# A change to a kernel

A Trainium2 kernel in raw Bass. Each change is traced through the code before it is run; then its result is given, and at the end why.

## The inputs

From the reference program:

~~~python
D_MODEL = 1024
BATCH = 1
SEQ = 256
DEPTH = 1
FOX_HEADS = 8
FOX_HEAD_DIM = 128
FOX_WIDTH = FOX_HEADS * FOX_HEAD_DIM
FOX_BLOCK = 128
GDN_HEADS = 8
GDN_HEAD_K = 128
GDN_HEAD_V = 128
GDN_K_WIDTH = GDN_HEADS * GDN_HEAD_K
GDN_V_WIDTH = GDN_HEADS * GDN_HEAD_V
GDN_CONV = 4
GDN_CONV_CH = 2 * GDN_K_WIDTH + GDN_V_WIDTH
GDN_CHUNK = 64
D_FF = 2816
FFN_CONV = 3
EPS = 1e-6
IN_SIZES = (FOX_WIDTH, FOX_WIDTH, FOX_WIDTH, FOX_HEADS,
            GDN_K_WIDTH, GDN_K_WIDTH, GDN_V_WIDTH, GDN_HEADS, GDN_HEADS, GDN_V_WIDTH,
            D_MODEL, D_MODEL)
D_IN = sum(IN_SIZES)
GRID_W = 64
NA_WIDTH = D_MODEL // 2
NA_HEADS = 8
NA_HEAD_DIM = NA_WIDTH // NA_HEADS
WIN_ROWS_MAX = 8
WIN_COLS = 16
POOL_WIDTH = D_MODEL - NA_WIDTH
POOL_WINDOWS = (2, 4, 8, 16)
POOL_GROUPS = len(POOL_WINDOWS)
POOL_GROUP_DIM = POOL_WIDTH // POOL_GROUPS
MIX_WIDTH = NA_WIDTH + POOL_WIDTH
IN_WIDTH = 3 * NA_WIDTH + POOL_WIDTH
D_FF_2 = -(-8 * D_MODEL // (3 * 256)) * 256
def setup_inputs(seed=0):
    out = dict(first_inputs(seed))
    for name, value in second_inputs(seed + 1).items():
        if name != "x":
            out[name + "_2"] = value
    return out
def setup_inputs(seed=0):
    import zlib
    import numpy as np
    out = dict(_drawn_inputs(seed))
    spreads = {}
    factors = {'gdn_norm': 2.929,
     'norm1_g_2': 4.546,
     'q_norm_g_2': 8.0,
     'k_norm_g_2': 8.0,
     'rpb_2': 19.992,
     'pool_scale_2': 5.232,
     'norm2_g_2': 12.524}
    for name, (base, spread) in spreads.items():
        noise = np.random.default_rng([zlib.crc32(name.encode()), seed]).standard_normal(out[name].shape)
        drawn = base * np.exp(spread * noise) if base else spread * noise
        out[name] = __import__('jax').numpy.asarray(drawn.astype(out[name].dtype))
    for name, factor in factors.items():
        out[name] = (out[name] * factor).astype(out[name].dtype)
    return out
~~~

## The kernel

This version passes the check below. Parts that the changes do not touch are left out, as marked.

~~~python
from contextlib import ExitStack
import numpy as np
import concourse.bass as bass
from concourse import mybir
F32 = mybir.dt.float32
F32R = mybir.dt.float32r
ALU = mybir.AluOpType
ACT = mybir.ActivationFunctionType
AX = mybir.AxisListType
P = 128
T = 256
TT = T // P
# ... lines 13 to 17 left out
FF = 2816
KF = FF // P
PW = 256
WIDE = 2 * PW
HALF = 4
# ... lines 23 to 25 left out
GRID = 64
GRID_ROWS = T // GRID
WIN_COLS = 16
# ... lines 29 to 40 left out
PARAMS = {}
# ... lines 42 to 48 left out
CONSTS = {}
# ... lines 50 to 54 left out
N_CONSTS = _at
GK, GQ, GV = 1, 0, 2
CONV_ORDER = [("k", 2), ("z", 0), ("k", 3), ("q", 0), ("z", 0), ("q", 1), ("q", 2), ("z", 1),
# ... lines 58 to 63 stand in the diff
        out.append((product, x, "fm" if fm else "tm", w, k0, kt, c0, PW))
    def add_wide(product, x, w, k0, kt, c0, apart=PW):
        out.append((product, x, "wide", w, k0, kt, c0, apart))
    for k in (0, HALF):
        for j in range(2):
            add(("k", j), "mix", True, "w_in", k, HALF, C_GK + j * PW)
    for i, (kind, j) in enumerate(CONV_ORDER):
# ... lines 71 to 97 left out
    for kind, j, c in (("qk2", 0, 0), ("qk2", 1, 1), ("u2", 0, 6), ("v2", 0, 4)):
        for k in (0, HALF):
            add_wide((kind, j), "norm1", "w_in_2", k, HALF, c * PW, 2 * PW if kind == "qk2" else PW)
    for k in (4, 0):
        for c in range(2):
            add_wide(("out2", c), "pooled" if k else "na", "w_out_2", k, HALF, c * WIDE)
    for k in (0, HALF):
        for s, w in enumerate(("w_gate_2", "w_up_2")):
            out.append((("up2", s, 0), "norm2", "hl", w, k, HALF, 0, PW))
# ... lines 107 to 126 stand in the diff
COPY_AT = {p: END[p[:2]] for p in SEQ} | {("k", 0): 4, ("k", 1): 5}
CONV_AT = {COPY_AT[p]: c for c, p in enumerate(CONVS)}
Z_AT = {COPY_AT[p]: p[1] for p in SEQ if p[0] == "z"}
CONV_BOTH = [c for c, p in enumerate(CONVS) if p not in (("k", 0), ("k", 1))]
SQUARED = [c for c, p in enumerate(CONVS) if p[0] != "v"]
# ... lines 132 to 134 left out
for _j in range(KF // 2):
    for _s in range(2):
        UP_AT.setdefault(END["up", _s, _j] if _j else END["up", 1, 0], []).append((_s, _j))
TAP_AT = {(END["up", s, j] + 2 if j else END["up", 1, 0] + 2 + s): (s, j) for s in range(2) for j in range(KF // 2)}
# ... lines 139 to 144 stand in the diff
        UP2_AT.setdefault(END["up2", _s, _j], []).append((_s, _j))
TAIL2_AT = {(END["up2", 1, j] + 1): j for j in range(KF // 2)}
RPB_AT = [END["up", 1, j] for j in (3, 4, 5, 6)]
MASK_AT = [END["up", 1, KF // 2 - 1] + 4 + i for i in range(HEADS)]
# ... lines 149 to 156 left out
def build(nc, a, out, scratch_a, scratch_x, scratch_c):
    ctx = ExitStack()
    with ctx:
        def sem(name):
            return ctx.enter_context(nc.semaphore(name))
        BASE, UNIT = 16512, 8192
        def at(name, shape, unit, dt=F32, skip=0):
            return nc.alloc_sbuf_tensor_at(name, shape, dt, offset=BASE + int(unit * UNIT) + skip)[:]
# ... lines 165 to 168 left out
        whi = [at(f"panel_hi{i}", [P, HALF * PW], 6 + i / 2, F32R) for i in range(4)]
        wlo = [at(f"panel_lo{i}", [P, HALF * PW], 8 + i / 2, F32R) for i in range(4)]
# ... lines 171 to 205 left out
        acth = at("act_hi", [P, KF, T], 11, F32R)
        actl = at("act_lo", [P, KF, T], 13.75, F32R)
# ... lines 208 to 211 left out
        f2_tanh = [at(f"f2_tanh{i}", [P, 2, T], 17, skip=2048 * i) for i in range(4)]
# ... lines 213 to 217 left out
        band = at("band", [P, 4, TT, T], 22)
        wpool = at("wpool", [P, 4, P], 23)
# ... lines 220 to 225 stand in the diff
        small_at = [BASE + 25 * UNIT]
        def small(name, shape, dt=F32, bytes_=4):
# ... lines 228 to 251 left out
        def C(name):
            lo, hi = CONSTS[name]
            return cst[:, lo:hi]
        def PR(name):
            lo, hi = PARAMS[name]
# ... lines 257 to 261 left out
        rsq, half_rsq = st[:, 120:124], st[:, 124:126]
# ... lines 263 to 281 left out
        def wide(i):
            return slice(i * WIDE, (i + 1) * WIDE)
# ... lines 284 to 318 left out
        s_x = [[sem(f"x_landed{m}_{c}") for c in range(2)] for m in range(TT)]
# ... lines 320 to 325 left out
        s_hi, s_lo, s_half = sem("half_hi_split"), sem("half_lo_split"), sem("half_multiplied")
# ... lines 327 to 361 left out
        s_rpb, s_band, s_wpool, s_gain = (sem(f"{n}_landed") for n in ("rpb", "band", "wpool", "gain_final"))
        s_rpb_masked = sem("rpb_masked")
        s_f_acc, s_f_taps, s_f_tanh, s_f_stt, s_f_mul, s_f_hi, s_f_lo = (
            sem(f"ffn_{n}") for n in ("copied", "taps", "tanh", "silu", "product", "hi", "lo"))
        s_n_sq, s_n_ss, s_n_ms, s_n_rs, s_n_tok = (sem(f"qk2_{n}") for n in ("squares", "sums", "means", "rsqrt",
                                                                            "normalised"))
        s_na_exp, s_na_rec, s_na_norm = (sem(f"na_{n}") for n in ("exp", "reciprocal", "normalised"))
# ... lines 369 to 374 stand in the diff
        rings = {"few": [0, 1], "conv": [4, 0, 1], "fox": [2, 3], "side": [4, 5, 6, 7], "gemm": [0, 1, 2, 3]}
        ring_at = dict.fromkeys(rings, 0)
        def bank_for(ring, key):
            n = rings[ring][ring_at[ring] % len(rings[ring])]
            ring_at[ring] += 1
            place[key] = (n, uses[n])
            uses[n] += 1
            return banks[n]
        def bank_of(key):
            return banks[place[key][0]]
        def room(key):
            n, use = place[key]
            return [(s_emptied[n], use)] if use else []
        def filled(key):
            return s_filled[place[key][0]], fill[key]
        def empties(key):
            return s_emptied[place[key][0]]
        def emptied(key):
            n, use = place[key]
            return s_emptied[n], use + 1
        def will_fill(key):
            n = place[key][0]
            times[n] += 1
            fill[key] = times[n]
            return s_filled[n]
        def product(key):
# ... lines 401 to 406 stand in the diff
            if key in CONVS and CONVS.index(key) in CONV_BOTH:
                return "conv"
            return "few" if END[key] <= END["gate_g", 1] else "gemm"
        def side(key):
            return bank_for("side", key)
# ... lines 412 to 415 left out
        weights = {"w_in": a["w_in"][0], "w_branch_fox": a["w_branch_fox"][0], "w_branch_gdn": a["w_branch_gdn"][0],
# ... lines 417 to 421 left out
        def panel_view(flat, how, k0, kt):
            n = WIDE if how == "wide" else PW
            return flat[:, k0 * n:(k0 + kt) * n].rearrange("p (k c) -> p k c", c=n)
        def raw_view(i, k0, kt):
            buf = raw_early[EARLY.index(i)] if i in EARLY else raw[i % 3]
            return panel_view(buf, PLAN[i][2], k0 + (HALF if i == 3 else 0), kt)
        def raw_landed(i):
# ... lines 429 to 434 stand in the diff
        X_OF = {"mix": (xhi, xlo), "ffn": (xhi, xlo), "norm1": (xhi, xlo), "norm2": (xhi, xlo), "yf": (yfh, yfl),
                "yg": (ygh, ygl), "y": (yh, yl), "act": (acth, actl), "act2": (acth, actl), "na": (mixh, mixl),
                "pooled": (mixh, mixl)}
        HALVES_OF = {"mix": x_halves, "norm2": x_halves}
        def x_ready(x, kx):
            j = kx // 2
            if x in ("mix", "ffn", "norm1", "norm2"):
                return emptied(("turn", x, j))
            if x == "yf":
                return emptied(("fox_y", 2 * j + 1))
            if x == "yg":
                return emptied(("yg", j))
            if x == "y":
                return emptied(("y_turn", j))
            if x == "act":
                return s_f_lo, j + 1
            if x == "act2":
                return s_g_lo, j + 1
            if x == "na":
                return emptied(("na_y", 2 * j + 1))
            return emptied(("pool_y", 2 * (j - 2) + 1))
        def load_key_bias(e, hh):
            e.dma_start(key_bias[:, 0:P], rows_of(0, hh, P)).then_inc(s_kb_in, 16)
            e.dma_start(key_bias[:, P:3 * P], rows_of(0, hh, T)).then_inc(s_kb_in, 16)
        def tensor_program(e):
# ... lines 460 to 467 stand in the diff
                targets = [(*key, 0), (*key, 1)] if two else [key]
                if first:
                    for target in targets:
                        bank_for(ring_of(key), target)
                xh, xl = X_OF[x]
                hi, lo = (panel_view(w[(n - 1) % 4], how, 0, kt) for w in (whi, wlo))
                for j, ks, landed in [(j, ks, landed) for ks, landed in
# ... lines 475 to 478 left out
                    js = slice(j * P, (j + 1) * P)
# ... lines 480 to 484 left out
                    for k in ks:
                        kx = kp + k0 + k
                        if x == "mix" and kx < HALF:
                            if ("1st", kx) not in waited:
                                waited.add(("1st", kx))
                                e.wait_ge(*emptied(("turn_1st", kx)))
                        elif (x, kx // 2) not in waited:
                            waited.add((x, kx // 2))
                            e.wait_ge(*x_ready(x, kx))
# ... lines 494 to 500 left out
                    if two and last and j == 0:
                        i_.then_inc(will_fill(targets[0]), 1)
                i_.then_inc(s_half, 1)
            def turn_x(x, j):
# ... lines 505 to 512 left out
                i_.then_inc(will_fill(key), 1)
            def turn_x_1st(f):
# ... lines 515 to 520 left out
                i_.then_inc(will_fill(key), 1)
            def turn_y(j):
# ... lines 523 to 531 left out
                i_.then_inc(will_fill(key), 1)
            def row_factor(x, order):
# ... lines 534 to 537 left out
                e.wait_ge(s_rms, order)
                for m in range(TT):
                    i_ = e.transpose(bank[:, m * P:(m + 1) * P], rsq[:, m:m + 1].broadcast_to([P, P]), ident)
                i_.then_inc(will_fill(key), 1)
            def conv_turn(c):
                key = ("conv_turn", c)
                b4 = units(side(key))
                src = conv_rows(c) if CONVS[c][0] == "k" else conv_tmp[SEQ.index(CONVS[c]) % 4]
# ... lines 546 to 551 left out
                i_.then_inc(will_fill(key), 1)
            def q_sums(c):
# ... lines 554 to 565 left out
                i_.then_inc(will_fill(key), 1)
# ... lines 567 to 667 left out
            def px_64(b):
                key = ("px", 2, b)
                bank = side(key)
                first, second = BLOCKS_64
# ... lines 672 to 677 left out
            def xp_64(b):
                key = ("xp", 2, b)
                bank = side(key)
                first, second = BLOCKS_64
# ... lines 682 to 828 left out
            def pool_out(g):
# ... lines 830 to 835 left out
                mm(bank[:, 0:T], wpool[:, g, :], poolT[:, g, :]).then_inc(will_fill(key), 1)
# ... lines 837 to 936 left out
        def scalar_program(e):
            def copy(o, i_, scale=1.0):
                return e.activation(o, i_, ACT.Copy, scale=scale)
            def split(n):
# ... lines 941 to 946 stand in the diff
                how = PLAN[i][2]
                copy(panel_view(whi[(n - 1) % 4], how, 0, kt), raw_view(i, k0, kt)).then_inc(s_hi, 1)
            def row_squares(sums, src, order):
                if order > 1:
                    e.wait_ge(s_sq_act, order - 1)
                e.activation(norm_junk[0][:, 0:src.shape[-1]], src[:, 0, :], ACT.Square,
                             accum_out=sums).then_inc(s_sq_act, 1)
# ... lines 954 to 972 left out
            def conv_low(c):
                p = CONVS[c]
                tmp_free(SEQ.index(p))
                for m in range(2):
                    e.wait_ge(*product_of(p, m))
# ... lines 978 to 1037 left out
            def z_tanh(j):
                for m in range(TT):
                    i_ = SEQ.index(("z", j, m))
                    tmp_free(i_)
                    e.wait_ge(*product_of(("z", j), m))
# ... lines 1043 to 1063 left out
            def px_64():
                first, second = BLOCKS_64
# ... lines 1066 to 1077 left out
            def fox_exp(hh):
                nm, sums = fox_stats(hh)
# ... lines 1080 to 1096 left out
            def gate(kind, c, dst):
                for m in range(TT):
                    e.wait_ge(*product_of((kind, c), m))
# ... lines 1100 to 1116 left out
            def ffn_hi(j):
                e.wait_ge(s_f_mul, j + 1)
                copy(acth[:, 2 * j:2 * j + 2, :], ff_tanh[j % 4]).then_inc(s_f_hi, 1)
            def by_token(kind, j):
                dst = {"qk2": qk2[:, j].rearrange("p t s c -> p t (s c)"), "u2": u2, "v2": v2}[kind]
                e.wait_ge(s_rms2, 3)
                for m in range(TT):
                    e.wait_ge(*product_of((kind, j), m))
# ... lines 1125 to 1131 left out
            def qk_turned(j, s_):
                e.wait_ge(s_gained[0], 1)
                e.wait_ge(s_gained[1], TT)
                e.wait_ge(*filled(("qk_turn", j, s_)))
                dst, gain = (k2T, "kg") if s_ else (q2T, "qg")
                copy(dst[:, 2 * j:2 * j + 2, :], pairs(bank_of(("qk_turn", j, s_))), PR(gain)) \
                    .then_inc(empties(("qk_turn", j, s_)), 1)
            def na_exp(hh):
                nm, sums = nst[:, hh, 0:2], nst[:, hh, 2:4]
# ... lines 1141 to 1157 left out
            def ffn2_low(s, j):
                if j >= 2:
                    e.wait_ge(s_g_mul, j - 1)
                for m in range(2):
                    e.wait_ge(*product_of(("up2", s, j), m))
                    copy(ff_acc[j % 2][s][:, m, :], bank_of(("up2", s, j, m))[:, T:2 * T]).then_inc(s_g_low, 1)
# ... lines 1164 to 1174 stand in the diff
            for c in range(2):
                e.wait_ge(s_x[0][c], 16)
                row_squares(x_sums[:, 0, c:c + 1], h[:, :, wide(c)], c + 1)
            e.wait_ge(s_raw_1st, 16)
            copy(panel_view(whi[0], "fm", 0, 2), raw_view(0, 0, 2)).then_inc(s_hi_1st, 1)
            e.wait_ge(*raw_landed(0))
            copy(panel_view(whi[0], "fm", 2, 2), raw_view(0, 2, 2)).then_inc(s_hi, 1)
# ... lines 1182 to 1194 left out
            for n in range(1, STEPS + 1):
# ... lines 1196 to 1362 left out
                if n - 3 in TAIL2_AT:
                    ffn2_hi(TAIL2_AT[n - 3])
                for s, j in UP2_AT.get(n, ()):
# ... lines 1366 to 1371 stand in the diff
        def vector_program(e):
            def split(n):
                if n > STEPS:
                    return
# ... lines 1376 to 1381 stand in the diff
            def row_squares(sums, src, order):
                if order > 1:
                    e.wait_ge(s_sq_dve, order - 1)
                e.tensor_tensor_reduce(norm_junk[1][:, 0:src.shape[-1]], src[:, 1, :], src[:, 1, :], 1.0, 0.0, ALU.mult,
                                       ALU.add, sums).then_inc(s_sq_dve, 1)
            def row_means(dst, sums, order, squares_done):
                e.wait_ge(s_sq_act, squares_done)
                e.wait_ge(s_sq_dve, squares_done)
                e.tensor_reduce(dst, sums, AX.X, ALU.add).then_inc(s_msum, 1)
                e.wait_ge(s_msum, order)
                e.tensor_scalar(rsq[:, 0:2], rsq[:, 0:2], 1.0 / D, EPS, ALU.mult, ALU.add).then_inc(s_mean, 1)
            def turn_x(x, j, gain, order):
                b3 = pairs(bank_of(("turn", x, j)))
                e.wait_ge(s_xhi, order)
# ... lines 1396 to 1562 left out
            def px_64():
                first, second = BLOCKS_64
# ... lines 1565 to 1568 left out
            def xp_64():
                first, second = BLOCKS_64
                for b in range(2):
                    dst = XT[first, units_8(b), second]
                    e.wait_ge(*filled(("xp", 2, b)))
                    e.tensor_tensor(dst, dst, bank_of(("xp", 2, b))[first].rearrange("p (u w) -> p u w", u=8),
                                    ALU.subtract).then_inc(empties(("xp", 2, b)), 1)
# ... lines 1576 to 1582 left out
            def fox_bias(hh):
                nm, _ = fox_stats(hh)
# ... lines 1585 to 1593 left out
            def fox_normalise(hh):
                _, sums = fox_stats(hh)
                pb = fox_p[hh % 3]
                e.wait_ge(s_fox_exp, hh + 1)
                e.reciprocal(sums, sums).then_inc(s_fox_rec, 1)
# ... lines 1599 to 1602 left out
            def fox_lo(hh):
                e.wait_ge(s_yf_hi, hh + 1)
                e.tensor_tensor(yfl[:, hh, :], bank_of(("fox_y", hh))[:, 0:T], yfh[:, hh, :].bitcast(F32),
                                ALU.subtract).then_inc(empties(("fox_y", hh)), 1)
            def branch(kind, c, gates, s_gate):
                for m in range(TT):
                    d = gates[:, m, wide(c)]
                    e.wait_ge(s_gate, TT * c + m + 1)
                    e.wait_ge(*product_of((kind, c), m))
                    e.tensor_tensor(d, bank_of((kind, c, m)), d, ALU.mult).then_inc(empties((kind, c, m)), 1)
            def mix_lo(j):
                e.wait_ge(s_y_hi, j + 1)
                e.tensor_tensor(yl[:, 2 * j:2 * j + 2, :], pairs(bank_of(("y_turn", j))),
                                yh[:, 2 * j:2 * j + 2, :].bitcast(F32), ALU.subtract).then_inc(empties(("y_turn", j)), 1)
            def add_to_h(kind, c):
                for m in range(TT):
                    e.wait_ge(*product_of((kind, c), m))
                    e.tensor_tensor(h[:, m, wide(c)], bank_of((kind, c, m)), h[:, m, wide(c)], ALU.add) \
                        .then_inc(empties((kind, c, m)), 1)
            def gained():
                e.wait_ge(s_gain, 16)
                for m in range(TT):
                    e.tensor_tensor(norm_gain[1][:, m, :], h[:, m, wide(1)], gain_final[:, wide(1)], ALU.mult) \
                        .then_inc(s_gained[1], 1)
            def add_to_gained(c):
                for m in range(TT):
                    e.wait_ge(*product_of(("out2", c), m))
# ... lines 1630 to 1638 stand in the diff
                                               ALU.add).then_inc(s_last_half, 1)
                        to = h[:, 1, 3 * PW:4 * PW]
                        e.scalar_tensor_tensor(to, bank_of(("down2", 1, 1))[:, PW:2 * PW], half_rsq[:, 1:2], to, ALU.mult,
                                               ALU.add).then_inc(empties(("down2", 1, 1)), 1)
                    else:
                        e.scalar_tensor_tensor(h[:, m, wide(c)], bank_of(("down2", c, m)), half_rsq[:, m:m + 1],
                                               h[:, m, wide(c)], ALU.mult, ALU.add).then_inc(empties(("down2", c, m)), 1)
# ... lines 1646 to 1667 left out
            def ffn_lo(j):
                e.wait_ge(s_f_hi, j + 1)
                e.tensor_tensor(actl[:, 2 * j:2 * j + 2, :], ff_tanh[j % 4], acth[:, 2 * j:2 * j + 2, :].bitcast(F32),
                                ALU.subtract).then_inc(s_f_lo, 1)
# ... lines 1672 to 1697 left out
            def na_normalise(hh):
                pb, sums = na_p[hh % 4], nst[:, hh, 2:4]
                e.wait_ge(s_na_exp, hh + 1)
                e.reciprocal(sums, sums).then_inc(s_na_rec, 1)
# ... lines 1702 to 1705 left out
            def na_lo(pair):
                e.wait_ge(s_na_hi, pair + 1)
                e.tensor_tensor(mixl[:, pair, :], bank_of(("na_y", pair))[:, 0:T],
                                mixh[:, pair, :].bitcast(F32), ALU.subtract).then_inc(empties(("na_y", pair)), 1)
# ... lines 1710 to 1728 left out
            def ffn2_silu(j):
                th = f2_tanh[j % 4]
                e.wait_ge(s_g_tanh, j + 1)
                e.scalar_tensor_tensor(th, th, 1.0, ff_acc[j % 2][0], ALU.add, ALU.mult).then_inc(s_g_stt, 1)
            def ffn2_lo(j):
# ... lines 1734 to 1739 stand in the diff
                row_squares(x_sums[:, 1, c:c + 1], h[:, :, wide(c)], c + 1)
            row_means(rsq[:, 0:2], x_sums, 1, 2)
            e.wait_ge(s_hi_1st, 1)
            e.tensor_tensor(panel_view(wlo[0], "fm", 0, 2), raw_view(0, 0, 2),
                            panel_view(whi[0], "fm", 0, 2).bitcast(F32), ALU.subtract).then_inc(s_lo_1st, 1)
# ... lines 1745 to 1750 left out
            e.wait_ge(s_hi, 1)
            e.tensor_tensor(panel_view(wlo[0], "fm", 2, 2), raw_view(0, 2, 2),
                            panel_view(whi[0], "fm", 2, 2).bitcast(F32), ALU.subtract).then_inc(s_lo, 1)
# ... lines 1754 to 1770 left out
            for n in range(1, STEPS + 1):
                split(n + 3)
                if n == 13:
                    e.wait_ge(s_sm_hi, 1)
                    e.tensor_tensor(wsml, wsm, wsmh.bitcast(F32), ALU.subtract).then_inc(s_sm_lo, 1)
# ... lines 1776 to 1908 left out
                if n == 76:
                    for b in range(4):
                        hi, lo = (y_[:, 2 * b:2 * b + 2, :].rearrange("p h (t q) -> p (h t) q", t=2)
                                  for y_ in (ygh, ygl))
                        e.wait_ge(s_yg_hi, b + 1)
                        e.scalar_tensor_tensor(lo, units(bank_of(("yg", b))), PR("gdn_norm"), hi.bitcast(F32), ALU.mult,
                                               ALU.subtract).then_inc(empties(("yg", b)), 1)
# ... lines 1916 to 1925 left out
                for j in range(4):
                    if j < 2 and n == END["fv", j]:
                        for m in range(TT):
                            e.wait_ge(*product_of(("fv", j), m))
                            e.tensor_copy(vf[:, m, wide(j)], bank_of(("fv", j, m))).then_inc(empties(("fv", j, m)), 1)
# ... lines 1931 to 2008 left out
                if n - 3 in TAIL2_AT:
                    ffn2_lo(TAIL2_AT[n - 3])
                if n - 1 in TAIL2_AT:
                    ffn2_silu(TAIL2_AT[n - 1])
                for s, j in UP2_AT.get(n, ()):
                    ffn2_scaled(s, j)
# ... lines 2015 to 2023 stand in the diff
                return e.tensor_tensor(cols, cols, minus_half.broadcast_to([P, n]), ALU.pow)
            def mask_key_bias(hh):
                e.wait_ge(s_kb_in, 32 * (hh + 1))
                for s in (slice(0, P), slice(2 * P, 3 * P)):
# ... lines 2028 to 2046 left out
            def ffn2_mul(j):
                th = f2_tanh[j % 4]
                e.wait_ge(s_g_stt, j + 1)
# ... lines 2050 to 2055 stand in the diff
            power(rsq[:, 0:2], 2).then_inc(s_rms, 1)
            for n in range(1, STEPS + 1):
                if n == 27:
# ... lines 2059 to 2092 left out
                    e.wait_ge(s_n_ms, QK_AT[n - 2] + 1)
                    power(qk_sums(QK_AT[n - 2]), 16).then_inc(s_n_rs, 1)
                if n == END["out2", 1] + 1:
# ... lines 2096 to 2102 stand in the diff
                    return
                _, _, how, w, k0, kt, c0, apart = PLAN[i]
                if i > 3 and i not in EARLY:
                    e.wait_ge(s_lo, LAST_HALF[BEFORE[i]] + 1)
                dst = raw_view(i, 0, kt)
                parts = 2 if apart != PW else 1
# ... lines 2109 to 2113 left out
            for c in range(2):
                e.dma_start(h[:, 0, wide(c)], x_rows[:, 0, wide(c)]).then_inc(s_x[0][c], 16)
            e.dma_start(cst[:, 0:P], a["constants"][:, 0:P]).then_inc(s_ident, 16)
            _, _, _, w, k0, _, c0, _ = PLAN[0]
            e.dma_start(raw_view(0, 0, 2), w_rows(weights[w], k0, 2, c0, PW)).then_inc(s_raw_1st, 16)
            e.dma_start(prm, a["params"]).then_inc(s_params, 16)
            e.dma_start(raw_view(0, 2, 2), w_rows(weights[w], k0 + 2, 2, c0, PW)).then_inc(raw_landed(0)[0], 16)
            for i in (1, 2):
                fetch(i)
            for i in (3, *EARLY, 7, 8):
                fetch(i)
            for n in range(1, STEPS + 1):
# ... lines 2126 to 2131 stand in the diff
                        .then_inc(s_small_ab, 16)
                if n == 6:
                    e.dma_start(cst[:, P:], a["constants"][:, P:]).then_inc(s_consts, 16)
# ... lines 2135 to 2181 left out
            for c, m in ((0, 0), (0, 1), (1, 0)):
                e.wait_ge(*emptied(("down2", c, m)))
                e.dma_start(out_rows[:, m, wide(c)], h[:, m, wide(c)]).then_inc(s_out, 16)
            e.wait_ge(*emptied(("down2", 1, 1)))
            e.dma_start(out_rows[:, 1, 3 * PW:4 * PW], h[:, 1, 3 * PW:4 * PW]).then_inc(s_out, 16)
# ... lines 2187 to 2194 left out
def _constants():
# ... lines 2196 to 2204 left out
    first = np.clip(q_col - WIN_COLS // 2, 0, GRID - WIN_COLS)
# ... lines 2206 to 2209 left out
def _bands():
    t = np.arange(T)
    b = np.zeros((4, T, T), np.float32)
    for g, w in enumerate(POOL_WINDOWS):
        lo, hi = np.clip(t - w // 2, 0, T), np.clip(t + w // 2, 0, T)
# ... lines 2215 to 2243 left out
    feed.update(rpb_skew=np.ascontiguousarray(skew), params=params, constants=_constants(), bands=_bands())
# ... lines 2245 to 2254 left out
~~~

## The check

Each version is built for the chip and then run in the instruction-level simulator with its race detector on. The run must end, and the outputs must be finite and agree with the reference within bounds. A version can fail by a data race, a semaphore race, a deadlock, NaN or inf, wrong values, a read of memory that it has not written, or a refusal by the build. The simulator fills memory that was never written with NaN and refuses most reads of bytes that still belong to an earlier tile. The race detector takes semaphore waits and drains, with what follows from them, as order. Queue order serves between TensorE's matmuls and transposes, except in the row-tile case below; on another engine it does not order a compute instruction's write after an earlier compute instruction's read, whatever the distance. It also counts as data races, when nothing orders them, two engines on one PSUM bank and 32-partition quadrant, reads included; two matmuls from different row tiles of one tiling mode into one bank and quadrant; and two Pool instructions in which different Q7 cores both read or both write the same 16 partitions, the cores being counted from each operand's start partition. A wait on an engine's compute instruction covers its earlier compute instructions. Most reads of SBUF or PSUM bytes last written under another tensor's name are refused, padding included.

## Change 1, to the kernel above

~~~diff
--- before.py
+++ after.py
@@ -58,6 +58,15 @@
               ("q", 3), ("v", 0), ("z", 1), ("v", 1), ("v", 2), ("v", 3)]
 KINDS = {"k": GK, "q": GQ, "v": GV}
 DOWN_ORDER = [(k, c) for k in range(0, KF - 6, HALF) for c in range(2)] + [(k, c) for c in range(2) for k in (16, 20)]
+GROUPS = 3
+DOWN2_ORDER = [(12, 0), (12, 1), (16, 0), (20, 0), (16, 1), (20, 1)]
+BLOCKS = ("b11", "b12", "b21", "b22")
+BLOCK_STEPS = ("t3", "b11", "b21", "b22", "t2", "t1", "t4")
+GROUP_ORDER = [("t3", "b11", None, "b21", "b22", "t2", None, "t1", None, "t4")] * (GROUPS - 1) \
+    + [("t3", "b11", None, "b21", "b22", "t2", "t1", None, "t4", None, None)]
+BLOCK_BANK = {"b11": ("p1",), "b21": ("down2", 0, 0), "b22": ("down2", 1, 0), "t4": ("down2", 0, 1), "t1": ("p5",),
+              "t2": ("p6",), "t3": ("p7",)}
+SUM_3, SUM_1, SUM_2, SUM_4 = range(4)
 def panels():
     out = []
     def add(product, x, fm, w, k0, kt, c0):
@@ -107,20 +116,32 @@
     for j in range(1, KF // 2):
         for s, w in enumerate(("w_gate_2", "w_up_2")):
             out.append((("up2", s, j), "norm2", "hl", w, 0, KD, j * PW, PW))
-    for k, c in DOWN_ORDER:
+    for k, c in DOWN2_ORDER:
         add_wide(("down2", c), "act2", "w_down_2", k, min(HALF, KF - k), c * WIDE)
     return out
 PLAN = panels()
 HALVES = [(i, k, min(n, p[5] - k)) for i, p in enumerate(PLAN) for n in (2 if p[2] == "wide" else HALF,)
           for k in range(0, p[5], n)]
+def with_blocks(halves):
+    plain = [x for x in halves if PLAN[x[0]][0][0] != "down2"]
+    down2 = iter(halves[len(plain):])
+    return plain + [next(down2) if b is None else (None, g, b) for g, order in enumerate(GROUP_ORDER) for b in order] \
+        + list(down2)
+HALVES = with_blocks(HALVES)
+BLOCK_AT = {(g, b): n + 1 for n, (i, g, b) in enumerate(HALVES) if i is None}
 EARLY = (4, 5, 6)
 LANDED = [16 * sum(1 + (PLAN[j][7] != PW) for j in range(i % 3, i + 1, 3) if j != 3 and j not in EARLY)
           for i in range(len(PLAN))]
 BEFORE = [{7: 1, 8: 2, 9: 3}.get(i, i - 3) for i in range(len(PLAN))]
 STEPS = len(HALVES)
-END = {PLAN[i][0]: n + 1 for n, (i, _, _) in enumerate(HALVES)}
-LAST_HALF = {i: n for n, (i, _, _) in enumerate(HALVES)}
-FIRST_HALF = {p[0]: min(n for n, (i, _, _) in enumerate(HALVES) if PLAN[i][0] == p[0]) for p in PLAN}
+END = {PLAN[i][0]: n + 1 for n, (i, _, _) in enumerate(HALVES) if i is not None}
+LAST_HALF = {i: n for n, (i, _, _) in enumerate(HALVES) if i is not None}
+FIRST_HALF = {p[0]: min(n for n, (i, _, _) in enumerate(HALVES) if i is not None and PLAN[i][0] == p[0]) for p in PLAN}
+DOWN2_BANKS = [("down2", c, m) for c in range(2) for m in range(TT)] + [("p1",), ("p5",), ("p6",), ("p7",)]
+TOUCHES = {key: [n + 1 for n, (i, _, b) in enumerate(HALVES)
+                 if (BLOCK_BANK[b] == key if i is None else PLAN[i][0] == key[:2])] for key in DOWN2_BANKS}
+for _c in range(2):
+    END["down2", _c] = max(TOUCHES["down2", _c, m][-1] for m in range(TT))
 SEQ = [("k", 0), ("k", 1)] + [q for i, p in enumerate(CONV_ORDER) if p not in CONV_ORDER[i + 1:]
                               for q in ([(*p, m) for m in range(TT)] if p[0] == "z" else [p])]
 CONVS = [p for p in SEQ if p[0] != "z"]
@@ -139,6 +160,8 @@
 TAPS_END = END["up", 1, KF // 2 - 1] + 1
 TAP_AT[TAPS_END] = TAP_AT.pop(TAPS_END + 1)
 TAIL_AT = {n: j for n, (s, j) in TAP_AT.items() if s == 1}
+BLOCKS_FROM = [END["up2", 1, 4], END["up2", 1, 6], BLOCK_AT[0, "t4"] - 2]
+SUMS_FROM = [BLOCKS_FROM[0] + 6, BLOCKS_FROM[1] + 6, BLOCK_AT[1, "t3"]]
 UP2_AT = {}
 for _j in range(KF // 2):
     for _s in range(2):
@@ -220,6 +243,12 @@
         poolT = at("poolT", [P, 4, T], 23.25)
         gain_final = at("gain_final", [P, D], 19.5)
         sq2 = at("sq2", [P, TT, 2, PW], 23.5)
+        block_at = [{"b11": 22, "b12": 22.5, "b21": 23, "b22": 23.5}, {"b11": 0, "b12": 0.5, "b21": 16.5, "b22": 21.5}]
+        block_raw = [{b: at(f"block_{b}_{i}", [P, HALF * PW], block_at[i][b]) for b in BLOCKS} for i in range(2)]
+        act_sums = [at(f"act_sums{i}", [P, 4, P], 21, skip=2048 * i) for i in range(2)]
+        act_sums_hi = at("act_sums_hi", [P, 2 * GROUPS, 4, P], 18, F32R)
+        act_sums_lo = at("act_sums_lo", [P, 2 * GROUPS, 4, P], 19.5, F32R)
+        sum_u, sum_v, minus_w, p5_less_v = [at(f"block_sum{i}", [P, WIDE], 1, skip=2048 * i) for i in range(4)]
         mixh, mixl = at("mix_hi", [P, KD, T], 11, F32R), at("mix_lo", [P, KD, T], 12, F32R)
         na_p = [at(f"na_p{i}", [P, TT, T], 13, skip=2048 * i) for i in range(4)]
         na_pT = [at(f"na_pT{i}", [P, TT, T], 14, skip=2048 * i) for i in range(4)]
@@ -369,6 +398,10 @@
         s_na_hi, s_pool_hi = sem("na_hi"), sem("pooled_hi")
         s_g_tanh, s_g_stt, s_g_mul, s_g_hi, s_g_lo = (sem(f"ffn2_{n}") for n in ("tanh", "silu", "product", "hi", "lo"))
         s_g_low, s_g_row, s_half_rsq = sem("ffn2_low_copied"), sem("ffn2_gate_scaled"), sem("half_row_rms")
+        s_block = [[sem(f"block_row{r}_landed{i}") for r in range(2)] for i in range(2)]
+        s_block_add = [{b: sem(f"block_{b}_added{i}") for b in ("b11", "b12")} for i in range(2)]
+        s_sums, s_sums_hi, s_sums_lo = sem("act_sums"), sem("act_sums_hi"), sem("act_sums_lo")
+        s_u_copied, s_block_sums = sem("p1_copied"), sem("block_sums")
         s_out, s_last_half = sem("output_written"), sem("first_half_of_last_output")
         banks = [ctx.enter_context(nc.psum_tensor(f"bank{i}", [P, 512], F32))[:, :] for i in range(8)]
         place, uses, fill, times = {}, [0] * 8, {}, [0] * 8
@@ -401,6 +434,9 @@
             return s_half, END[key]
         def product_of(key, m):
             return product(key) if m else filled((*key, 0))
+        def down2_done(c, m):
+            n = TOUCHES["down2", c, m][-1]
+            return (s_half, n) if m or HALVES[n - 1][0] is None else filled(("down2", c, 0))
         def ring_of(key):
             if key[0] == "z" or key in (("fv", 0), ("fq", 0), ("fk", 0)):
                 return "fox"
@@ -429,6 +465,24 @@
             if i in EARLY:
                 return s_raw_early[EARLY.index(i)], 16
             return (s_raw_4th, 16) if i == 3 else (s_raw[i % 3], LANDED[i])
+        def block_rows(g, b):
+            r, c = int(b[1]) - 1, int(b[2]) - 1
+            w = weights["w_down_2"][g * HALF * P:(g + 1) * HALF * P, wide(c)]
+            return w.rearrange("(k r p) c -> r p k c", r=2, p=P)[r]
+        def block_view(t_):
+            return t_.rearrange("p (k c) -> p k c", c=WIDE)
+        KEPT_IN = {"b11": "b11", "b21": "b21", "b22": "b22", "t1": "b11", "t3": "b12", "t2": "b12", "t4": "b12"}
+        ADDED = {"t1": 1, "t3": 1, "t2": 2, "t4": 3}
+        ADDS = {"b11": 1, "b12": 3}
+        def block_landed(g, b):
+            return s_block[g % 2][int(b[1]) - 1], 32 * (g // 2 + 1)
+        def block_added(g, b):
+            buf = KEPT_IN[b]
+            return s_block_add[g % 2][buf], 16 * (g // 2 * ADDS[buf] + ADDED[b])
+        def block_ready(g, b):
+            return block_landed(g, b) if b in BLOCKS else block_added(g, b)
+        def block_split(g, b):
+            return s_lo, BLOCK_AT[g, b]
         def rows_of(sums, h0, n):
             src = scratch_c[sums]
             return bass.AP(tensor=src.tensor, offset=src.offset + h0 * T, ap=[[0, P], [1, n]])
@@ -460,8 +514,65 @@
             def mm(o, l, r, start=True, stop=True):
                 return e.matmul(o, l, r, start=start, stop=stop, skip_group_check=True)
             waited = set()
+            def x_ready_for(x, kx):
+                if (x, kx // 2) not in waited:
+                    waited.add((x, kx // 2))
+                    e.wait_ge(*x_ready(x, kx))
+            def down2_bank(n, key):
+                if n == TOUCHES[key][0]:
+                    for s, v in room(key):
+                        e.wait_ge(s, v)
+                return bank_of(key), n == TOUCHES[key][0], n == TOUCHES[key][-1]
+            def down2_first():
+                for key in DOWN2_BANKS:
+                    bank_for("side" if len(key) == 1 else "gemm", key)
+            def block_product(n):
+                _, g, b = HALVES[n - 1]
+                hi, lo = (panel_view(w[(n - 1) % 4], "wide", 0, 2) for w in (whi, wlo))
+                o, first, last = down2_bank(n, BLOCK_BANK[b])
+                e.wait_ge(s_lo, n)
+                for k in range(2):
+                    j = 2 * g + k
+                    if b in ("b11", "b21", "t4"):
+                        x_ready_for("act2", 2 * j)
+                        tile, tokens = {"b11": (2 * j, 0), "b21": (2 * j + 1, 0), "t4": (2 * j + 1, 1)}[b]
+                        xh, xl = (x_[:, tile, tokens * P:(tokens + 1) * P] for x_ in (acth, actl))
+                    else:
+                        if ("sums", j) not in waited:
+                            waited.add(("sums", j))
+                            e.wait_ge(s_sums_lo, j + 1)
+                        which = {"t1": SUM_1, "t2": SUM_2, "t3": SUM_3, "b22": SUM_4}[b]
+                        xh, xl = (x_[:, j, which, :] for x_ in (act_sums_hi, act_sums_lo))
+                    for m, (xx, ww) in enumerate(((xh, hi), (xl, hi), (xh, lo))):
+                        i_ = mm(o, xx, ww[:, k, :], first and k == 0 and m == 0, last and k == 1 and m == 2)
+                i_.then_inc(s_half, 1)
+            def down2_product(n):
+                i, k0, kt = HALVES[n - 1]
+                (_, c), x, how, _, kp, _, _, _ = PLAN[i]
+                hi, lo = (panel_view(w[(n - 1) % 4], how, 0, kt) for w in (whi, wlo))
+                e.wait_ge(s_lo, n)
+                for j in range(TT):
+                    o, first, last = down2_bank(n, ("down2", c, j))
+                    js = slice(j * P, (j + 1) * P)
+                    for k in range(kt):
+                        kx = kp + k0 + k
+                        x_ready_for(x, kx)
+                        for m, (xx, ww) in enumerate(((acth, hi), (actl, hi), (acth, lo))):
+                            i_ = mm(o, xx[:, kx, js], ww[:, k, :], first and k == 0 and m == 0,
+                                    last and k == kt - 1 and m == 2)
+                    if last and j == 0:
+                        i_.then_inc(will_fill(("down2", c, 0)), 1)
+                i_.then_inc(s_half, 1)
             def gemm(n):
                 i, k0, kt = HALVES[n - 1]
+                if n == END["up2", 1, KF // 2 - 1] + 1:
+                    down2_first()
+                if i is None:
+                    block_product(n)
+                    return
+                if PLAN[i][0][0] == "down2":
+                    down2_product(n)
+                    return
                 key, x, how, _, kp, _, _, _ = PLAN[i]
                 first, last = n - 1 == FIRST_HALF[key], n == END[key]
                 two = how in ("wide", "hl")
@@ -941,6 +1052,12 @@
                 if n > STEPS:
                     return
                 i, k0, kt = HALVES[n - 1]
+                if i is None:
+                    g, b = k0, kt
+                    e.wait_ge(*block_ready(g, b))
+                    e.wait_ge(s_half, n - 4)
+                    copy(whi[(n - 1) % 4], block_raw[g % 2][KEPT_IN[b]]).then_inc(s_hi, 1)
+                    return
                 e.wait_ge(*raw_landed(i))
                 if n > 4:
                     e.wait_ge(s_half, n - 4)
@@ -1164,11 +1281,15 @@
             def ffn2_tanh(j):
                 if j >= 4:
                     e.wait_ge(s_g_lo, j - 3)
+                    e.wait_ge(s_sums, 3 * min(j - 3, 2 * GROUPS))
                 e.wait_ge(s_g_row, j + 1)
                 e.activation(f2_tanh[j % 4], ff_acc[j % 2][0], ACT.Tanh, scale=0.5).then_inc(s_g_tanh, 1)
             def ffn2_hi(j):
                 e.wait_ge(s_g_mul, j + 1)
                 copy(acth[:, 2 * j:2 * j + 2, :], f2_tanh[j % 4]).then_inc(s_g_hi, 1)
+                if j < 2 * GROUPS:
+                    e.wait_ge(s_sums, 3 * j + 3)
+                    copy(act_sums_hi[:, j], act_sums[j % 2]).then_inc(s_sums_hi, 1)
             x_rows = a["x"][0].rearrange("(t p) d -> p t d", p=P)
             for c in range(2):
                 e.dma_start(h[:, 1, wide(c)], x_rows[:, 1, wide(c)]).then_inc(s_x[1][c], 16)
@@ -1366,6 +1487,9 @@
                     ffn2_low(s, j)
                 if n in TAIL2_AT:
                     ffn2_tanh(TAIL2_AT[n])
+                if n == TOUCHES["p1",][-1]:
+                    e.wait_ge(s_block_sums, 1)
+                    copy(sum_u, bank_of(("p1",))).then_inc(s_u_copied, 1)
             out_rows = out[0].rearrange("(t p) d -> p t d", p=P)
             e.wait_ge(s_last_half, 1)
             e.dma_start(out_rows[:, 1, 2 * PW:3 * PW], h[:, 1, 2 * PW:3 * PW]).then_inc(s_out, 16)
@@ -1376,6 +1500,11 @@
                 i, k0, kt = HALVES[n - 1]
                 w = (n - 1) % 4
                 e.wait_ge(s_hi, n)
+                if i is None:
+                    g, b = k0, kt
+                    e.tensor_tensor(wlo[w], block_raw[g % 2][KEPT_IN[b]], whi[w].bitcast(F32), ALU.subtract) \
+                        .then_inc(s_lo, 1)
+                    return
                 hi, lo = (panel_view(x[w], PLAN[i][2], 0, kt) for x in (whi, wlo))
                 e.tensor_tensor(lo, raw_view(i, k0, kt), hi.bitcast(F32),
                                 ALU.subtract).then_inc(s_lo, 1)
@@ -1630,9 +1759,35 @@
                     e.scalar_tensor_tensor(h[:, m, wide(c)], norm_gain[c][:, m, :], rsq[:, m:m + 1],
                                            bank_of(("out2", c, m)), ALU.mult, ALU.add) \
                         .then_inc(empties(("out2", c, m)), 1)
+            def add_to_rows(c, m, what):
+                return e.scalar_tensor_tensor(h[:, m, wide(c)], what, half_rsq[:, m:m + 1], h[:, m, wide(c)], ALU.mult,
+                                              ALU.add)
+            BLOCK_SUMS = 8
+            def block_sums(n):
+                if n == TOUCHES["p1",][-1]:
+                    e.wait_ge(s_half, n)
+                    e.wait_ge(s_half_rsq, 1)
+                    add_to_rows(0, 0, bank_of(("p1",))).then_inc(s_block_sums, 1)
+                if n == TOUCHES["p6",][-1]:
+                    e.wait_ge(s_half, n)
+                    e.wait_ge(s_u_copied, 1)
+                    e.tensor_tensor(sum_u, bank_of(("p6",)), sum_u, ALU.add).then_inc(s_block_sums, 1)
+                    e.wait_ge(s_block_sums, 2)
+                    e.tensor_tensor(sum_v, bank_of(("p7",)), sum_u, ALU.add).then_inc(s_block_sums, 1)
+                if n == TOUCHES["p5",][-1]:
+                    e.wait_ge(s_half, n)
+                    e.tensor_tensor(minus_w, bank_of(("p5",)), sum_u, ALU.subtract).then_inc(s_block_sums, 1)
+                    e.wait_ge(s_block_sums, 3)
+                    e.tensor_tensor(p5_less_v, bank_of(("p5",)), sum_v, ALU.subtract).then_inc(s_block_sums, 1)
+                if n == TOUCHES["p5",][-1] + 1:
+                    e.wait_ge(s_block_sums, 5)
+                    add_to_rows(1, 0, minus_w).then_inc(s_block_sums, 1)
+                    add_to_rows(0, 1, sum_v).then_inc(s_block_sums, 1)
+                    add_to_rows(1, 1, p5_less_v).then_inc(s_block_sums, 1)
             def add_scaled_to_h(c):
                 for m in range(TT):
-                    e.wait_ge(*product_of(("down2", c), m))
+                    e.wait_ge(*down2_done(c, m))
+                    e.wait_ge(s_block_sums, BLOCK_SUMS)
                     if (c, m) == (1, 1):
                         to = h[:, 1, 2 * PW:3 * PW]
                         e.scalar_tensor_tensor(to, bank_of(("down2", 1, 1))[:, 0:PW], half_rsq[:, 1:2], to, ALU.mult,
@@ -1734,6 +1889,10 @@
                 e.wait_ge(s_g_hi, j + 1)
                 e.tensor_tensor(actl[:, 2 * j:2 * j + 2, :], f2_tanh[j % 4], acth[:, 2 * j:2 * j + 2, :].bitcast(F32),
                                 ALU.subtract).then_inc(s_g_lo, 1)
+                if j < 2 * GROUPS:
+                    e.wait_ge(s_sums_hi, j + 1)
+                    e.tensor_tensor(act_sums_lo[:, j], act_sums[j % 2], act_sums_hi[:, j].bitcast(F32), ALU.subtract) \
+                        .then_inc(s_sums_lo, 1)
             e.memset(zeros, 0.0).then_inc(s_zeros, 1)
             for c in range(2):
                 e.wait_ge(s_x[1][c], 16)
@@ -2015,9 +2174,9 @@
                 if n == END["up2", 1, 0]:
                     e.wait_ge(s_rms, 5)
                     e.tensor_scalar(half_rsq, rsq[:, 0:2], 0.5, None, ALU.mult).then_inc(s_half_rsq, 1)
+                block_sums(n)
                 for c in range(2):
                     if n == END["down2", c]:
-                        e.wait_ge(s_half_rsq, 1)
                         add_scaled_to_h(c)
         def pool_program(e):
             def power(cols, n):
@@ -2050,6 +2209,23 @@
                 for m in range(2):
                     e.wait_ge(*emptied(("up2", 1, j, m)))
                 e.tensor_tensor(th, th, ff_acc[j % 2][1], ALU.mult).then_inc(s_g_mul, 1)
+            def act2_sums(j):
+                x_, s_ = f2_tanh[j % 4].rearrange("p k (m t) -> p (k m) t", m=2), act_sums[j % 2]
+                if j >= 2:
+                    e.wait_ge(s_sums_lo, j - 1)
+                e.wait_ge(s_g_mul, j + 1)
+                e.tensor_tensor(s_[:, SUM_3:SUM_1 + 1, :], x_[:, 0:2, :], x_[:, 1:4:2, :], ALU.subtract).then_inc(s_sums, 1)
+                e.wait_ge(s_sums, 3 * j + 1)
+                e.tensor_tensor(s_[:, SUM_2, :], s_[:, SUM_1, :], x_[:, 0, :], ALU.subtract).then_inc(s_sums, 1)
+                e.wait_ge(s_sums, 3 * j + 2)
+                e.tensor_tensor(s_[:, SUM_4, :], x_[:, 2, :], s_[:, SUM_2, :], ALU.add).then_inc(s_sums, 1)
+            def add_block(g, b, src, after, split=True):
+                buf = KEPT_IN[b]
+                e.wait_ge(*block_ready(g, after))
+                if split:
+                    e.wait_ge(*block_split(g, after))
+                e.dma_start(block_view(block_raw[g % 2][buf]), block_rows(g, src), accum_op=ALU.add) \
+                    .then_inc(s_block_add[g % 2][buf], 16)
             e.memset(minus_half, -0.5).then_inc(s_minus_half, 1)
             e.wait_ge(s_minus_half, 1)
             e.wait_ge(s_mean, 1)
@@ -2096,7 +2272,19 @@
                     e.wait_ge(s_mean, 5)
                     power(rsq[:, 0:2], 2).then_inc(s_rms, 1)
                 if n - 1 in TAIL2_AT:
-                    ffn2_mul(TAIL2_AT[n - 1])
+                    j = TAIL2_AT[n - 1]
+                    ffn2_mul(j)
+                    if j < 2 * GROUPS:
+                        act2_sums(j)
+                for g in range(GROUPS):
+                    if n == SUMS_FROM[g]:
+                        add_block(g, "t3", "b22", "b12", False)
+                    if n == BLOCK_AT[g, "t3"] - 2:
+                        add_block(g, "t2", "b11", "t3")
+                    if n == BLOCK_AT[g, "b11"] - 2:
+                        add_block(g, "t1", "b12", "b11")
+                    if n == BLOCK_AT[g, "t2"] - 2:
+                        add_block(g, "t4", "b21", "t2")
         def sync_program(e):
             def fetch(i):
                 if i >= len(PLAN):
@@ -2126,6 +2314,14 @@
                 for i in range(9, len(PLAN)):
                     if LAST_HALF[BEFORE[i]] + 1 == n + 3:
                         fetch(i)
+                for g in range(GROUPS):
+                    for at_, b in zip(range(0, 8, 2) if g < 2 else (0, 0, 0, 0), ("b12", "b11", "b21", "b22")):
+                        if n == BLOCKS_FROM[g] + at_:
+                            if g < 2:
+                                e.wait_ge(*emptied(("out2", 1, 1)))
+                            else:
+                                e.wait_ge(*block_split(g - 2, {"b11": "t1", "b12": "t4"}.get(b, b)))
+                            e.dma_start(block_view(block_raw[g % 2][b]), block_rows(g, b)).then_inc(block_landed(g, b)[0], 16)
                 if n == 3:
                     e.dma_start(wsm[:, :, 0:HEADS], w_rows(weights["w_in"], 0, KD, C_FF, HEADS)).then_inc(s_small_f, 16)
                     e.dma_start(wsm[:, :, HEADS:SMALL], w_rows(weights["w_in"], 0, KD, C_GA, 2 * HEADS)) \
~~~

### Trace

1. Hunks in order.
- `GROUPS = 3`, `DOWN2_ORDER` (k 12, 16, 20), `GROUP_ORDER`, `BLOCK_BANK`: k-tiles 0..11 of down2 become seven block products per group.
- `with_blocks`, `BLOCK_AT`, `TOUCHES`, `END["down2", c]`; `BLOCKS_FROM`, `SUMS_FROM`.
- SBUF: `block_raw` (units 22 to 24; 0, 0.5, 16.5, 21.5), `act_sums` (21 to 21.5), `act_sums_hi` (18 to 19.5), `act_sums_lo` (19.5 to 21), `block_sum0..3` (1 to 2).
- Semaphores `s_block`, `s_block_add`, `s_sums*`, `s_u_copied`, `s_block_sums`; helpers `down2_done`, `block_landed`, `block_added`.
- TensorE: `block_product`, `down2_product`, eight banks from "gemm" and "side".
- ScalarE: block split, `ffn2_tanh` wait, hi of sums, copy of p1.
- VectorE: block split, `block_sums`, lo of sums; `s_half_rsq` wait moved.
- Pool: `act2_sums`, accumulate DMAs. Sync: block loads.

2. Step numbers. Let E = `END["up2", 1, 10]`. Each later up2 panel has 8 k-tiles in two halves, so `END["up2", 1, j]` = E − 4(10 − j). Down2 panels give 2, 2, 2, 1, 2, 1 = 10 halves; `None` slots take 3+3+4 = 10. Group 0: t3 E+1, b11 +2, plain +3, b21 +4, b22 +5, t2 +6, plain +7, t1 +8, plain +9, t4 +10. Group 1 is the same plus 10. Group 2: t3 +21, b11 +22, plain +23, b21 +24, b22 +25, t2 +26, t1 +27, plain +28, t4 +29, plain +30, +31. Plain halves: (12,0) at +3, +7; (12,1) at +9, +13; (16,0) at +17, +19; (20,0) at +23; (16,1) at +28, +30; (20,1) at +31. `BLOCKS_FROM` = E−24, E−16, E+8; `SUMS_FROM` = E−18, E−10, E+11.

3. Is the algebra right? Let a, b be the even k-tile for tokens 0, 1 and c, d the odd one; `x_` holds a, b, c, d. `x_[:, 0:2] − x_[:, 1:4:2]` gives S3 = a−b, S1 = b−d. S2 = b−d−a, S4 = c+S2. Weights: t3 = B12+B22, t2 = t3+B11, t4 = t2+B21, t1 = B11+B12. p1 = aB11, p5 = S1·t1, p6 = S2·t2, p7 = S3·t3, U = p1+p6.
- C11 = p1 + cB21, correct.
- C12 = p5 − U + S4·B22. B11: (b−d) − a − (b−d−a) = 0. B12: (b−d) − S2 = a. B22: −S2+S4 = c. Correct.
- C21 = U + p7 + d·t4. B11: a+S2+d = b. B12, B22: S2+a−b+d = 0. B21: d. Correct.
- C22 = p5 − V + plain k ≥ 12. B11: (b−d) − a − S2 = 0. B12: (b−d) − S2 − (a−b) = b. B22: −S2 − (a−b) = d. Correct.
`block_rows` "(k r p)" takes tile 4g+2k+r, matching j = 2g+k.

4. Can different increments meet `s_block`? `block_landed` is 32·(g//2+1), both DMAs of a row in full. Set 0, row 0: group 2's b12 is issued after `block_split(0, "t4")`, which follows the waits for 32 by split b11 and by `add_block` t3. Row 1: b21 of group 2 waits `s_lo` ≥ E+4, but the sync queue has already waited E+10 for b12, so both waits at 32 lie before. Closed by the b12-first order.

5. `s_block_add`: b12 chain 16, 32, 48, then 64, 80, 96 for g = 2; each `add_block` first waits `block_ready(g, after)`, the full previous count, and `block_split(g, after)` for the readers. One DMA is in flight per semaphore. Accumulation from GpSimd is the permitted path per the Trainium skill, "DMA: Bandwidth & Descriptors", and the wait on the earlier DMA's semaphore that it demands is present.

6. Deadlock in the lookahead? VectorE runs `split(n + 3)` at the head of step n. Split of t2 (group 0, E+6) happens at n = E+3; Pool issues it at n = E−1 after `s_lo` ≥ E+1, done at n = E−2. Pool's `ffn2_mul(9)` at n = E−2 needs `ffn2_silu(9)`, VectorE step E−2, after split(E+1), whose add came at E−18. `ffn2_mul(10)` at E+2 needs silu at VectorE step E+2, behind split(E+5) = b22, a plain load. t4 is added at Pool step E+4 after `s_lo` ≥ E+6, split at VectorE step E+7. Group 2's loads wait `s_lo` ≥ E+10; t3 added at E+11, split at n = E+18. Pool order at E+9..E+14: t2(1), t1(1), t3(2), t4(1), each waiting only on earlier loads, adds or splits. Sync `fetch`: panel (20,0) waits E+7, first needed +23; (16,1) waits E+13; (20,1) waits E+19. No cycle forms.

7. PSUM. `TOUCHES`: (0,0) first +2, last +24; (1,0) first +5, last +31; (0,1) first +3, last +29; (1,1) first +9, last +31. Each first touch carries `start` and writes 512 columns, a whole bank. `down2_done`: (0,0) gives `s_half` E+24, (0,1) E+29, (1,0) `filled`, incremented at +31 with j = 0. Gemm and side rings give four distinct banks each, guarded by `room`. p1 is read by two engines: ScalarE waits `s_block_sums` 1; VectorE never returns to it. p7 (last +21) is read after `s_half` E+26; p5 after E+27.

8. `s_block_sums` counts: 1; 2, 3; 4, 5; 6, 7, 8 = `BLOCK_SUMS`. Waits at 2, 3, 5, 8 order each read after its write on VectorE. `add_to_rows(0, 0)` and the final add to `h[:, 0, wide(0)]` are ordered by the wait for 8. `s_half_rsq` is waited at +22, before every use.

9. `act_sums[j % 2]` reuse: `s_sums_lo` ≥ j−1 covers the lo read of j−2, which waited `s_sums_hi`. `f2_tanh` reuse: j = 4 waits `s_sums` 3, j = 9, 10 wait 18, the maximum. Pool operands all start at partition 0 with 128 partitions, so each core keeps its own slice; the three sums are chained by waits.

10. Aliasing. `block_raw[0]` covers `band`, `wpool`, `poolT`, `sq2`; the load waits `emptied(("out2", 1, 1))`, which follows out2's matmuls, themselves after `pool_y` and `na_y`. `act_sums_lo` covers `gain_final`, read in `gained()`; the write follows up2 work that depends on out2. `block_b21_1` at 16.5 to 17 begins exactly where `actl` ends: 13.75 + 22528/8192 = 16.5, and `f2_tanh` starts at 17. The places of `raw`, `h`, `ff_acc`, `norm_gain` and the norm2 `xhi` are in left-out lines, so overlap with units 0 to 2 and 18 to 22 cannot be decided here. Every read of a new name covers only bytes already written under it: 4096 bytes per block, 2048 per sum.

11. Accuracy. Weight sums are fp32 and then split into hi and lo like every panel; the block scheme adds cancellation of a small factor only.

12. Weighing. The printed lines show correct algebra, consistent counts and no cycle. The riskiest new access is the accumulate DMA into `block_raw[g % 2]["b12"]` over bytes that ScalarE and VectorE have just split; `e.wait_ge(*block_split(g, after))` closes it, since `s_lo` follows `s_hi`. Residual risk lies in overlaps with unprinted tensors and in build limits on semaphores. The version is expected to pass.

Verdict before the run: it passes the check (chance of passing: 66 in 100).

### Result

The version passed the check. It also gave the right result on a Trainium2 chip.

## Why change 1 passed

A near version failed with a data race:

~~~text
PsumBankConflict: PSUM bank conflict (core 0): DVE READ(bank4) and the earlier Activation READ(bank4) both use PSUM bank 4, partitions 0-31, and nothing orders them: the earlier instruction is Activation instruction #702 and engine DVE is only synchronized with Activation instructions through #701.
Prior Instruction I-7375 : ACT Activation wait:S[half_multiplied]>=252 out=[dt.float32@block_sum0_147_set:[[512, 128], [1, 512]]] in=[dt.float32@bank4_set:[[512, 128], [1, 512]], 0, 1, 0] func=ActivationFunctionType.Copy  update:S[p1_copied]++1
[cut]
~~~

From that version to this one:

~~~diff
--- before.py
+++ after.py
@@ -1489,5 +1489,5 @@
                     ffn2_tanh(TAIL2_AT[n])
                 if n == TOUCHES["p1",][-1]:
-                    e.wait_ge(s_half, n)
+                    e.wait_ge(s_block_sums, 1)
                     copy(sum_u, bank_of(("p1",))).then_inc(s_u_copied, 1)
             out_rows = out[0].rearrange("(t p) d -> p t d", p=P)
~~~

The tightest place is bank `("p1",)`, which two engines read in the same step, `TOUCHES["p1",][-1]`. VectorE runs `add_to_rows(0, 0, bank_of(("p1",))).then_inc(s_block_sums, 1)`, and ScalarE runs `copy(sum_u, bank_of(("p1",)))`. The line `e.wait_ge(s_block_sums, 1)` holds the copy until VectorE's read has completed. It also covers the matmuls, because VectorE waited `s_half` ≥ n before that increment. VectorE does not read p1 again, and in `block_sums` only VectorE reads p5, p6 and p7.

The near version had `e.wait_ge(s_half, n)` in that place, so the same count released both readers and nothing ordered them. The message shows this: Activation I-7375 waits only on `half_multiplied` ≥ 252, reads `bank4` into `block_sum0` and increments `p1_copied`. The conflicting DVE READ(bank4) is likely `add_to_rows(0, 0, ...)`; the message is cut before it names the instruction.

The rule comes from the Trainium skill, "PSUM — Partial Sum Buffer": two engines on one bank and 32-partition quadrant collide even when both only read, which raises an error and returns wrong data. The message agrees. The near version on a chip: not run.

The trace in hindsight. Step 7 decided it: it noted that two engines read p1 and named the wait for `s_block_sums` 1. Step 12 ranked the accumulate DMA as riskiest instead.

Step 7 holds one false number: "(0,0) first +2". Step +2 is b11, which `BLOCK_BANK` sends to `("p1",)`. The first touch of `("down2", 0, 0)` is the plain half (12,0) at +3. The finding stands, since `first` is taken from `TOUCHES`.

Step 5 says that each `add_block` waits for `block_split(g, after)`. The t3 call passes `False` and skips that wait. This is safe, because no split reads a group's b12 before t3 is added to it.

Step 2 assumed the unprinted `KD` to be 8. Step 10 rested on left-out lines for units 0 to 2 and 18 to 22. The pass settles those overlaps, the semaphore limit and step 11's accuracy for these inputs.

To carry over. When a change gives one PSUM bank readers on both ScalarE and VectorE, check that something orders one reader after the other's read, such as a wait on a semaphore incremented by that read. A shared wait on the matmul's semaphore does not order them.
